# A change to a kernel

A Trainium2 kernel in Tile. Each change is traced through the code before it is run; then its result is given, and at the end why.

## The reference

~~~python
import math
import jax, jax.numpy as jnp
from jax import lax
import numpy as np
D_MODEL = 1024
BATCH = 1
SEQ = 1024
DEPTH = 2
N_MIXERS = 2
CONV_EXPAND = 2
CONV_WIDTH = D_MODEL * CONV_EXPAND
CONV_K = 3
HEAD_DIM = 64
HEADS_PER_GROUP = D_MODEL // HEAD_DIM
DILATED_GROUPS = ((128, 1), (512, 4), (2048, 16))
N_GROUPS = len(DILATED_GROUPS)
ATTN_WIDTH = HEADS_PER_GROUP * HEAD_DIM
QKV_COLS = N_GROUPS * 3 * ATTN_WIDTH
BLOCK = 128
N_BUCKETS = 32
MAX_DISTANCE = 2048
EPS = 1e-6
N_CONV_LAYERS = (DEPTH + 1) // 2
N_ATTN_LAYERS = DEPTH // 2
kernel_name = "hybrid_shortconv_dilated_attn_trunk"
def rms_norm(x, g):
    xf = x.astype(jnp.float32)
    y = xf * lax.rsqrt(jnp.mean(xf * xf, axis=-1, keepdims=True) + EPS)
    return (y * g.astype(jnp.float32)).astype(x.dtype)
def t5_bucket(dist):
    max_exact = N_BUCKETS // 2
    d = jnp.maximum(dist, 1).astype(jnp.float32)
    large = max_exact + (jnp.log(d / max_exact) / math.log(MAX_DISTANCE / max_exact)
                         * (N_BUCKETS - max_exact)).astype(jnp.int32)
    large = jnp.minimum(large, N_BUCKETS - 1)
    return jnp.where(dist < max_exact, dist, large)
def short_conv_mixer(h, w_in, w_conv, w_out):
    S = h.shape[1]
    proj = h @ w_in
    b_gate, c_gate, u, z = jnp.split(proj, 4, axis=-1)
    v = c_gate * u
    vp = jnp.pad(v, ((0, 0), (CONV_K - 1, 0), (0, 0)))
    conv = sum(w_conv[k] * vp[:, k:k + S] for k in range(CONV_K))
    y = b_gate * conv * jax.nn.silu(z)
    return y @ w_out
def dilated_group_attention(q, k, v, bias_tab, window, dilation):
    B, S, H, Dh = q.shape
    L = S // dilation
    nb = -(-L // BLOCK)
    Lp = nb * BLOCK
    span = window // dilation
    def to_sub(t):
        t = t.reshape(B, L, dilation, H, Dh).transpose(0, 2, 3, 1, 4)
        t = jnp.pad(t, ((0, 0), (0, 0), (0, 0), (0, Lp - L), (0, 0)))
        return t.reshape(B, dilation, H, nb, BLOCK, Dh)
    def band(t):
        prev = jnp.pad(t, ((0, 0), (0, 0), (0, 0), (1, 0), (0, 0), (0, 0)))[:, :, :, :-1]
        return jnp.concatenate([prev, t], axis=4)
    qs = to_sub(q)
    kb = band(to_sub(k))
    vb = band(to_sub(v))
    logits = jnp.einsum('brhnqd,brhnkd->brhnqk', qs, kb).astype(jnp.float32) * (HEAD_DIM ** -0.5)
    a = jnp.arange(BLOCK)[:, None]
    kk = jnp.arange(2 * BLOCK)[None, :]
    step = BLOCK + a - kk
    blk = jnp.arange(nb)[:, None, None]
    key_pos = (blk - 1) * BLOCK + kk[None]
    valid = (step >= 0) & (step <= span) & (key_pos >= 0)
    bucket = t5_bucket(jnp.clip(step, 0, span) * dilation)
    bias = bias_tab.astype(jnp.float32)[bucket].transpose(2, 0, 1)[:, None]
    logits = jnp.where(valid, logits + bias, -jnp.inf)
    lse = jax.nn.logsumexp(logits, axis=-1)
    probs = jnp.exp(logits - lse[..., None])
    out = jnp.einsum('brhnqk,brhnkd->brhnqd', probs.astype(v.dtype), vb)
    out = out.reshape(B, dilation, H, Lp, Dh)[:, :, :, :L]
    out = out.transpose(0, 3, 1, 2, 4).reshape(B, S, H, Dh)
    lse = lse.reshape(B, dilation, H, Lp)[:, :, :, :L]
    lse = lse.transpose(0, 3, 1, 2).reshape(B, S, H)
    return out, lse
def dilated_attention_mixer(h, w_in, q_gain, k_gain, w_out, rel_bias):
    B, S, _ = h.shape
    proj = h @ w_in
    qkv = proj[..., :QKV_COLS].reshape(B, S, N_GROUPS, 3, HEADS_PER_GROUP, HEAD_DIM)
    z = proj[..., QKV_COLS:]
    outs, lses = [], []
    for g, (window, dilation) in enumerate(DILATED_GROUPS):
        q = rms_norm(qkv[:, :, g, 0], q_gain[g])
        k = rms_norm(qkv[:, :, g, 1], k_gain[g])
        bias_g = rel_bias[:, g * HEADS_PER_GROUP:(g + 1) * HEADS_PER_GROUP]
        o, l = dilated_group_attention(q, k, qkv[:, :, g, 2], bias_g, window, dilation)
        outs.append(o)
        lses.append(l)
    alpha = jax.nn.softmax(jnp.stack(lses, axis=0), axis=0)
    o = jnp.sum(alpha[..., None] * jnp.stack(outs, axis=0).astype(jnp.float32), axis=0)
    y = o.reshape(B, S, ATTN_WIDTH).astype(h.dtype) * jax.nn.silu(z)
    return y @ w_out
def setup_inputs(seed: int = 0) -> dict:
    key = jax.random.key(seed)
    ks = jax.random.split(key, 12)
    f32 = jnp.float32
    nc, na = N_CONV_LAYERS, N_ATTN_LAYERS
    x = jax.random.normal(ks[0], (BATCH, SEQ, D_MODEL), f32)
    conv_norm = 1.0 + 0.1 * jax.random.normal(ks[1], (nc, D_MODEL), f32)
    conv_w_in = jax.random.normal(ks[2], (nc, D_MODEL, 4 * CONV_WIDTH), f32) * D_MODEL ** -0.5
    conv_w = jax.random.normal(ks[3], (nc, CONV_K, CONV_WIDTH), f32) * CONV_K ** -0.5
    conv_w_out = jax.random.normal(ks[4], (nc, CONV_WIDTH, D_MODEL), f32) * CONV_WIDTH ** -0.5
    attn_norm = 1.0 + 0.1 * jax.random.normal(ks[5], (na, D_MODEL), f32)
    attn_w_in = jax.random.normal(ks[6], (na, D_MODEL, QKV_COLS + ATTN_WIDTH), f32) * D_MODEL ** -0.5
    attn_q_gain = 1.0 + 0.1 * jax.random.normal(ks[7], (na, N_GROUPS, HEAD_DIM), f32)
    attn_k_gain = 1.0 + 0.1 * jax.random.normal(ks[8], (na, N_GROUPS, HEAD_DIM), f32)
    attn_w_out = jax.random.normal(ks[9], (na, ATTN_WIDTH, D_MODEL), f32) * ATTN_WIDTH ** -0.5
    rel_bias = 0.5 * jax.random.normal(ks[10], (N_BUCKETS, N_GROUPS * HEADS_PER_GROUP), f32)
    return {"x": x, "conv_norm": conv_norm, "conv_w_in": conv_w_in, "conv_w": conv_w,
            "conv_w_out": conv_w_out, "attn_norm": attn_norm, "attn_w_in": attn_w_in,
            "attn_q_gain": attn_q_gain, "attn_k_gain": attn_k_gain, "attn_w_out": attn_w_out,
            "rel_bias": rel_bias}
def reference(x, conv_norm, conv_w_in, conv_w, conv_w_out, attn_norm, attn_w_in,
              attn_q_gain, attn_k_gain, attn_w_out, rel_bias):
    for i in range(DEPTH):
        j = i // N_MIXERS
        if i % N_MIXERS == 0:
            h = rms_norm(x, conv_norm[j])
            x = x + short_conv_mixer(h, conv_w_in[j], conv_w[j], conv_w_out[j])
        else:
            h = rms_norm(x, attn_norm[j])
            x = x + dilated_attention_mixer(h, attn_w_in[j], attn_q_gain[j], attn_k_gain[j],
                                            attn_w_out[j], rel_bias)
    return x
_drawn_inputs = setup_inputs
def setup_inputs(seed=0):
    import zlib
    import numpy as np
    out = dict(_drawn_inputs(seed))
    spreads = {}
    factors = {'attn_norm': 4.017, 'attn_q_gain': 8.0, 'attn_k_gain': 8.0}
    for name, (base, spread) in spreads.items():
        noise = np.random.default_rng([zlib.crc32(name.encode()), seed]).standard_normal(out[name].shape)
        drawn = base * np.exp(spread * noise) if base else spread * noise
        out[name] = __import__('jax').numpy.asarray(drawn.astype(out[name].dtype))
    for name, factor in factors.items():
        out[name] = (out[name] * factor).astype(out[name].dtype)
    return out
~~~

## The kernel

This version passes the check below.

~~~python
import math
from contextlib import ExitStack
import numpy as np
import concourse.bass as bass
import concourse.tile as tile
from concourse import mybir
from concourse._compat import with_exitstack
F32 = mybir.dt.float32
F32R = mybir.dt.float32r
I32 = mybir.dt.int32
AF = mybir.ActivationFunctionType
OP = mybir.AluOpType
AX = mybir.AxisListType
PSUM = bass.MemoryType.PSUM
DRAM = bass.MemoryType.DRAM
P = 128
D = 1024
S = 1024
KT = D // P
HALF = 512
E = 2048
NE = E // P
H = 16
HP = H // 2
G = 3
EPS = 1e-6
NEG = -1.0e30
@with_exitstack
def trunk(ctx: ExitStack, tc: tile.TileContext, a, out):
    nc = tc.nc
    consts = ctx.enter_context(tc.tile_pool(name="consts", bufs=1))
    dram = ctx.enter_context(tc.tile_pool(name="dram", bufs=1, space=DRAM))
    bigp = ctx.enter_context(tc.tile_pool(name="bigp", bufs=1))
    wp = ctx.enter_context(tc.tile_pool(name="wp", bufs=4))
    def const(name, shape):
        t = consts.tile(shape, F32, name=name)
        nc.gpsimd.dma_start(t, a[name])
        return t
    def load_w(src, n=1024):
        lo = wp.tile([P, 1024], F32R, name="wlo", tag="wlo", bufs=3)[:, :n]
        hi = wp.tile([P, 1024], F32R, name="whi", tag="whi", bufs=3)[:, :n]
        raw = wp.tile([P, 1024], F32, name="wraw", tag="wraw", bufs=2)[:, :n]
        nc.sync.dma_start(raw, src)
        nc.scalar.activation(hi, raw, AF.Copy)
        nc.vector.tensor_tensor(lo, raw, hi.bitcast(F32), op=OP.subtract)
        return hi, lo
    def rsqrt(pool, src, n, name, y=None):
        if y is None:
            y = pool.tile([P, n], F32, name=name, tag=name)
        t = pool.tile([P, n], F32, name=name + "t", tag=name + "t")
        nc.vector.tensor_scalar(y.bitcast(I32), src.bitcast(I32), -0.5, 1597463007.0, op0=OP.mult, op1=OP.add)
        for _ in range(3):
            nc.vector.tensor_tensor(t, y, y, op=OP.mult)
            nc.vector.scalar_tensor_tensor(t, t, -0.5, src, op0=OP.mult, op1=OP.mult)
            nc.vector.scalar_tensor_tensor(y, t, 1.5, y, op0=OP.add, op1=OP.mult)
        return y
    g1 = const("conv_norm", [P, KT])
    ident = const("ident", [P, P])
    ones = consts.tile([P, 1], F32, name="ones")
    nc.gpsimd.memset(ones, 1.0)
    ms2 = consts.tile([P, 24], F32, name="ms2")
    sqacc = consts.tile([P, S], F32, name="sqacc")
    def mean_square(pool, acc, ps, n, view):
        for j in range(n):
            nc.tensor.matmul(ps[:, j:j + 1], view(acc, j), ones, start=True, stop=True)
    bigs = ExitStack()
    big = bigs.enter_context(tc.tile_pool(name="big", bufs=1))
    h = big.tile([P, KT, 2, S], F32R, name="h", tag="big")
    y32 = bigp.tile([P, NE, S], F32, name="y32", tag="big")
    x1d = dram.tile([KT, P, S], F32, name="x1d")
    vecd = dram.tile([G, H, 512], F32, name="vecd")
    sk0 = dram.tile([H, P * 385], F32, name="sk0")
    sk1 = dram.tile([H, P * 385], F32, name="sk1")
    sk2 = dram.tile([H, P * 257], F32, name="sk2")
    szd = dram.tile([HP, P, S], F32, name="szd")
    yd = dram.tile([HP, P, S], F32, name="yd")
    od = dram.tile([HP, S, 2, 132], F32, name="od")
    with tc.tile_pool(name="rp", bufs=1) as rp, tc.tile_pool(name="cps", bufs=7, space=PSUM) as cps, \
            tc.tile_pool(name="cst", bufs=1, space=PSUM) as cst:
        R = rp.tile([P, S], F32, name="R")
        R2 = rp.tile([P, S], F32, name="R2")
        def load_x(hf):
            cs = slice(hf * HALF, hf * HALF + HALF)
            for kt in range(KT):
                xt = y32[:, 8 + kt, cs]
                nc.sync.dma_start(xt, a["x"][hf, kt])
                hi, lo = h[:, kt, 0, cs], h[:, kt, 1, cs]
                nc.scalar.activation(hi, xt, AF.Copy, scale=g1[:, kt:kt + 1])
                nc.vector.scalar_tensor_tensor(lo, xt, g1[:, kt:kt + 1], hi.bitcast(F32), op0=OP.mult,
                                               op1=OP.subtract)
        def squares(hf):
            cs = slice(hf * HALF, hf * HALF + HALF)
            nc.scalar.activation(sqacc[:, cs], y32[:, 8, cs], AF.Square)
            for kt in range(1, KT):
                sq = y32[:, kt, cs]
                nc.scalar.activation(sq, y32[:, 8 + kt, cs], AF.Square)
                nc.gpsimd.tensor_tensor(sqacc[:, cs], sqacc[:, cs], sq, op=OP.add)
        def row_stats(hf):
            cs = slice(hf * HALF, hf * HALF + HALF)
            ps = cst.tile([P, HALF], F32, name="st", tag="st")
            mean_square(cp, sqacc, ps, 4, lambda t, j: t[:, hf * HALF + j * P:hf * HALF + (j + 1) * P])
            ms = cp.tile([P, 4], F32, name="ms", tag="ms")
            nc.vector.tensor_scalar(ms, ps[:, :4], 1.0 / D, EPS, op0=OP.mult, op1=OP.add)
            rt = rsqrt(cp, ms, 4, "rt")
            pb = cst.tile([P, HALF], F32, name="st", tag="st")
            for j in range(4):
                nc.tensor.transpose(pb[:, j * P:(j + 1) * P], rt[:, j:j + 1].to_broadcast([P, P]), ident)
            nc.scalar.activation(R[:, cs], pb, AF.Copy)
            nc.scalar.activation(R2[:, cs], R[:, cs], AF.Square)
        cw = const("conv_w", [P, NE, 3])
        g2 = const("attn_norm", [P, KT])
        def tables(vp, v):
            if v == 0:
                nc.gpsimd.dma_start(rel[:32], a["rel_bias"])
                nc.gpsimd.memset(rel[32:33], NEG)
            oh = vp.tile([33, 512], F32, name="oh", tag="oh", bufs=1)
            nc.gpsimd.dma_start(oh, a["onehot"][v])
            pv = cst.tile([P, HALF], F32, name="st", tag="st")
            nc.tensor.matmul(pv[:H], rel[:, v * H:(v + 1) * H], oh, start=True, stop=True)
            vs = vp.tile([H, 512], F32, name="vs", tag="vs", bufs=1)
            nc.scalar.activation(vs, pv[:H], AF.Copy)
            nc.gpsimd.dma_start(vecd[v], vs)
        def skew(v, h0):
            sk, w = ((sk0, 384), (sk1, 384), (sk2, 256))[v]
            nc.gpsimd.dma_start(sk[h0:h0 + 4].rearrange("h (i m) -> i h m", m=w + 1)[:, :, :w],
                                vecd[v, h0:h0 + 4][None, :, :w].to_broadcast([P, 4, w]))
        with tc.tile_pool(name="cp", bufs=2) as cp:
            rel = cp.tile([33, G * H], F32, name="rel", tag="rel", bufs=1)
            for e in range(NE):
                if e == 1:
                    for v in range(G):
                        tables(cp, v)
                elif 2 <= e < 14:
                    skew((e - 2) // 4, 4 * ((e - 2) % 4))
                vb = cp.tile([P, 2 + S], F32, name="vb", tag="vb")
                nc.gpsimd.memset(vb[:, 0:2], 0.0)
                us, sz, pB = {}, {}, {}
                W = {}
                def unit(k, hf):
                    evac(k, hf, products(k, hf))
                def products(k, hf):
                    cs = slice(hf * HALF, hf * HALF + HALF)
                    if k not in W:
                        W[k] = load_w(a["conv_w_in"][e, k])
                    whi, wlo = W[k]
                    ps = cps.tile([P, HALF], F32, name="pp", tag="pp")
                    for kt in range(KT):
                        ws = slice(kt * P, kt * P + P)
                        nc.tensor.matmul(ps, whi[:, ws], h[:, kt, 0, cs], start=(kt == 0), stop=False)
                        nc.tensor.matmul(ps, whi[:, ws], h[:, kt, 1, cs], start=False, stop=False)
                        nc.tensor.matmul(ps, wlo[:, ws], h[:, kt, 0, cs], start=False, stop=(kt == KT - 1))
                    return ps
                def evac(k, hf, ps):
                    cs = slice(hf * HALF, hf * HALF + HALF)
                    if k == 0:
                        us[hf] = cp.tile([P, HALF], F32, name="us", tag="us")
                        nc.vector.tensor_tensor(us[hf], ps, R2[:, cs], op=OP.mult)
                    elif k == 1:
                        nc.vector.tensor_tensor(vb[:, 2 + hf * HALF:2 + hf * HALF + HALF], ps, us[hf], op=OP.mult)
                    elif k == 2:
                        zs = cp.tile([P, HALF], F32, name="zs", tag="zs")
                        nc.vector.tensor_tensor(zs, ps, R[:, cs], op=OP.mult)
                        sz[hf] = cp.tile([P, HALF], F32, name="sz", tag="sz")
                        nc.scalar.activation(sz[hf], zs, AF.Silu)
                        nc.gpsimd.tensor_tensor(sz[hf], sz[hf], R[:, cs], op=OP.mult)
                    else:
                        t = cp.tile([P, HALF], F32, name="t", tag="t")
                        o = hf * HALF
                        nc.scalar.activation(t, vb[:, o:o + HALF], AF.Copy, scale=cw[:, e, 0:1])
                        nc.vector.scalar_tensor_tensor(t, vb[:, o + 1:o + 1 + HALF], cw[:, e, 1:2], t, op0=OP.mult,
                                                       op1=OP.add)
                        nc.vector.scalar_tensor_tensor(t, vb[:, o + 2:o + 2 + HALF], cw[:, e, 2:3], t, op0=OP.mult,
                                                       op1=OP.add)
                        nc.vector.tensor_tensor(t, ps, t, op=OP.mult)
                        nc.gpsimd.tensor_tensor(y32[:, e, cs], t, sz[hf], op=OP.mult)
                if e == 0:
                    W[0] = load_w(a["conv_w_in"][0, 0])
                    for hf in range(2):
                        load_x(hf)
                        ps = {k: products(k, hf) for k in range(3)}
                        squares(hf)
                        row_stats(hf)
                        for k in range(3):
                            evac(k, hf, ps[k])
                    unit(3, 0)
                    unit(3, 1)
                else:
                    for k in range(4):
                        for hf in range(2):
                            unit(k, hf)
    yhl = big.tile([P, NE, 2, HALF], F32R, name="yhl", tag="big")
    with tc.tile_pool(name="ops", bufs=7, space=PSUM) as ops, tc.tile_pool(name="op", bufs=3) as op, \
            tc.tile_pool(name="x1p", bufs=10) as x1p:
        x1t = {}
        h1 = None
        def split(hf):
            cs = slice(hf * HALF, hf * HALF + HALF)
            for kt in range(NE):
                hi, lo = yhl[:, kt, 0], yhl[:, kt, 1]
                nc.scalar.activation(hi, y32[:, kt, cs], AF.Copy)
                nc.vector.tensor_tensor(lo, y32[:, kt, cs], hi.bitcast(F32), op=OP.subtract)
        def make_h1(hf, dt):
            cs = slice(hf * HALF, hf * HALF + HALF)
            hi, lo = h1[:, dt, 0, cs], h1[:, dt, 1, cs]
            nc.scalar.activation(hi, x1t[hf, dt], AF.Copy, scale=g2[:, dt:dt + 1])
            nc.vector.scalar_tensor_tensor(lo, x1t[hf, dt], g2[:, dt:dt + 1], hi.bitcast(F32), op0=OP.mult,
                                           op1=OP.subtract)
        for hf in range(2):
            cs = slice(hf * HALF, hf * HALF + HALF)
            split(hf)
            if hf == 1:
                h1 = bigp.tile([P, KT, 2, S], F32R, name="h1", tag="big")
                for dt in range(KT):
                    make_h1(0, dt)
            for dt in range(KT):
                xt = op.tile([P, HALF], F32, name="xr", tag="xr")
                nc.gpsimd.dma_start(xt, a["x"][hf, dt])
                ps = ops.tile([P, HALF], F32, name="pp", tag="pp")
                for c in range(2):
                    whi, wlo = load_w(a["conv_w_out"][dt, c])
                    for k8 in range(8):
                        kt = c * 8 + k8
                        ws = slice(k8 * P, k8 * P + P)
                        nc.tensor.matmul(ps, whi[:, ws], yhl[:, kt, 0], start=(kt == 0), stop=False)
                        nc.tensor.matmul(ps, whi[:, ws], yhl[:, kt, 1], start=False, stop=False)
                        nc.tensor.matmul(ps, wlo[:, ws], yhl[:, kt, 0], start=False, stop=(kt == NE - 1))
                x1 = x1p.tile([P, HALF], F32, name="x1", tag="x1")
                x1t[hf, dt] = x1
                nc.vector.tensor_tensor(x1, ps, xt, op=OP.add)
                nc.gpsimd.dma_start(x1d[dt, :, cs], x1)
                if dt == 0:
                    nc.scalar.activation(sqacc[:, cs], x1, AF.Square)
                else:
                    sq = op.tile([P, HALF], F32, name="sq", tag="sq", bufs=2)
                    nc.scalar.activation(sq, x1, AF.Square)
                    nc.gpsimd.tensor_tensor(sqacc[:, cs], sqacc[:, cs], sq, op=OP.add)
                if hf == 1:
                    make_h1(1, dt)
    bigs.close()
    swap = const("swap", [P, P])
    gain = const("gain", [P, G, 2])
    rtok = consts.tile([P, 24], F32, name="rtok")
    er2 = consts.tile([P, 32], F32, name="er2")
    with tc.tile_pool(name="pp", bufs=3, space=PSUM) as pp, tc.tile_pool(name="sp", bufs=2, space=PSUM) as sp, \
            tc.tile_pool(name="ptp", bufs=1, space=PSUM) as ptp, tc.tile_pool(name="opp", bufs=2, space=PSUM) as opp, \
            tc.tile_pool(name="ap", bufs=2) as ap, tc.tile_pool(name="sm", bufs=2) as sm, \
            tc.manual_schedule(engines={mybir.EngineType.PE}):
        def temp(shape):
            t = ap.tile(shape, F32, name="tmp", tag="tmp", bufs=4)
            return t
        def raw_tile():
            t = ap.tile([P, HALF], F32, name="raw", tag="raw", bufs=4)
            return t
        def qk_tile(dt):
            t = ap.tile([P, S], dt, name="qk", tag="qk", bufs=10)
            return t
        R1 = sqacc
        def stats():
            ps = pp.tile([P, HALF], F32, name="pp", tag="pp")
            for g in range(G):
                mean_square(sm, sqacc, ps[:, 8 * g:], 8, lambda t, j: blk(t, g, j))
            nc.vector.tensor_scalar(ms2, ps[:, :24], 1.0 / D, EPS, op0=OP.mult, op1=OP.add)
            rsqrt(sm, ms2, 24, "rt", rtok)
        def spread():
            for hf in range(2):
                pb = pp.tile([P, HALF], F32, name="pp", tag="pp")
                for j in range(4):
                    b = hf * 4 + j
                    nc.tensor.transpose(pb[:, j * P:(j + 1) * P], rtok[:, b:b + 1].to_broadcast([P, P]), ident)
                nc.scalar.activation(R1[:, hf * HALF:(hf + 1) * HALF], pb, AF.Copy)
                pb2 = pp.tile([P, HALF], F32, name="pp", tag="pp")
                for j in range(4):
                    b = hf * 4 + j
                    nc.tensor.transpose(pb2[:, j * P:(j + 1) * P], ms2[:, b:b + 1].to_broadcast([P, P]), ident)
                mt = temp([P, HALF])
                nc.vector.transpose(mt.rearrange("p (c q) -> p c q", q=32), pb2.rearrange("p (c q) -> p c q", q=32))
                nc.vector.tensor_scalar(er2[:, hf * 16:(hf + 1) * 16],
                                        mt.rearrange("p (c q) -> p c q", q=32)[:, :, 0], 8.0 * EPS, None, op0=OP.mult)
        def blk(t, g, b):
            if g == 0:
                return t[:, b * P:(b + 1) * P]
            if g == 1:
                return t.rearrange("p (n s c) -> p c n s", n=2, c=4)[:, b // 2, b % 2]
            return t.rearrange("p (i r) -> p r i", r=8)[:, b]
        items = []
        marks = {}
        y2 = {}
        def item(load=None):
            it = {"load": load, "thunks": [], "w": None}
            items.append(it)
            return it
        def project(it, load, hfs, done):
            it = item(load) if it is None else it
            def kt_step(hf, kt):
                cs = slice(hf * HALF, hf * HALF + HALF)
                whi, wlo = it["w"]
                if kt == 0:
                    it["ps"] = pp.tile([P, HALF], F32, name="pp", tag="pp")
                ps = it["ps"]
                ws = slice(kt * P, kt * P + P)
                nc.tensor.matmul(ps, whi[:, ws], h1[:, kt, 0, cs], start=(kt == 0), stop=False)
                nc.tensor.matmul(ps, whi[:, ws], h1[:, kt, 1, cs], start=False, stop=False)
                nc.tensor.matmul(ps, wlo[:, ws], h1[:, kt, 0, cs], start=False, stop=(kt == KT - 1))
                if kt == KT - 1:
                    done(hf, ps)
            for hf in hfs:
                for kt in range(KT):
                    it["thunks"].append((0.645, lambda hf=hf, kt=kt: kt_step(hf, kt)))
        def proj_z(hp):
            def done(hf, ps):
                cs = slice(hf * HALF, hf * HALF + HALF)
                zs = temp([P, HALF])
                nc.vector.tensor_tensor(zs, ps, R1[:, cs], op=OP.mult)
                nc.scalar.activation(zs, zs, AF.Silu)
                nc.gpsimd.dma_start(szd[hp, :, cs], zs)
            project(None, lambda: load_w(a["wz"][hp]), (0, 1), done)
        QK = {}
        def proj_qk(hp, g):
            u = {}
            def done(which):
                def f(hf, ps):
                    if "st" not in u:
                        u["st"] = sm.tile([P, 2, 32], F32, name="st", tag="st")
                    raw = raw_tile()
                    u[which, hf] = raw
                    nc.scalar.activation(raw, ps, AF.Copy, scale=gain[:, g, which:which + 1])
                    sq = temp([P, HALF])
                    nc.scalar.activation(sq, ps, AF.Square)
                    nc.vector.tensor_reduce(out=u["st"][:, which, hf * 16:(hf + 1) * 16],
                                            in_=sq.rearrange("p (c q) -> p c q", q=32), op=OP.add, axis=AX.X,
                                            apply_transpose=True)
                return f
            for which in range(2):
                project(None, lambda which=which: load_w(a["wqk"][hp, g, which]), (0, 1), done(which))
            def norm():
                pst = pp.tile([P, HALF], F32, name="pp", tag="pp")
                nc.tensor.matmul(pst[:, :64], swap, u["st"].rearrange("p w c -> p (w c)"), start=True, stop=True)
                ag = sm.tile([P, 2, 32], F32, name="ag", tag="ag")
                nc.vector.scalar_tensor_tensor(ag, pst[:, :64].rearrange("p (w c) -> p w c", w=2), 8.0 / 64,
                                               er2[:, None, :].to_broadcast([P, 2, 32]), op0=OP.mult, op1=OP.add)
                u["ri"] = rsqrt(sm, ag.rearrange("p w c -> p (w c)"), 64, "ri")
                QK[hp, g] = [qk_tile(F32) for _ in range(2)] if g == 2 else [qk_tile(F32R) for _ in range(5)]
            def scale(which, hf):
                lo, up = slice(0, 64), slice(64, 128)
                t = QK[hp, g]
                cs = slice(hf * HALF, hf * HALF + HALF)
                raw = u[which, hf]
                rb = temp([P, HALF])
                nc.vector.transpose(rb.rearrange("p (c q) -> p c q", q=32),
                                    u["ri"][:, which * 32 + hf * 16:which * 32 + (hf + 1) * 16, None]
                                    .to_broadcast([P, 16, 32]))
                if g == 2:
                    nc.gpsimd.tensor_tensor(t[which][:, cs], raw, rb, op=OP.mult)
                    return
                q0, q1, ql, k0, k1 = t
                q0f, q1f, k0f, k1f = (x.bitcast(F32) for x in (q0, q1, k0, k1))
                nc.vector.tensor_tensor(raw, raw, rb, op=OP.mult)
                if which == 0:
                    nc.scalar.activation(q0[lo, cs], raw[lo], AF.Copy)
                    nc.scalar.activation(q0[up, cs], raw[lo], AF.Copy)
                    nc.scalar.activation(q1[lo, cs], raw[up], AF.Copy)
                    nc.scalar.activation(q1[up, cs], raw[up], AF.Copy)
                    nc.vector.tensor_tensor(ql[lo, cs], raw[lo], q0f[lo, cs], op=OP.subtract)
                    nc.vector.tensor_tensor(ql[up, cs], raw[up], q1f[up, cs], op=OP.subtract)
                else:
                    nc.scalar.activation(k0[lo, cs], raw[lo], AF.Copy)
                    nc.scalar.activation(k1[up, cs], raw[up], AF.Copy)
                    nc.vector.tensor_tensor(k0[up, cs], raw[lo], k0f[lo, cs], op=OP.subtract)
                    nc.vector.tensor_tensor(k1[lo, cs], raw[up], k1f[up, cs], op=OP.subtract)
            return [norm] + [lambda w=w, hf=hf: scale(w, hf) for hf in range(2) for w in range(2)]
        VS = {}
        def proj_v(quad, g):
            it = item(lambda: (load_w(a["wv"][quad, g, 0]), load_w(a["wv"][quad, g, 1])))
            wide = {}
            def step(b, kt):
                if (quad, g) not in VS:
                    VS[quad, g] = ap.tile([P, 8, 256], F32, name="V", tag="V")
                V = VS[quad, g]
                if b % 2 == 0 and kt == 0:
                    wide["ps"] = pp.tile([P, 2, 256], F32, name="pp", tag="pp")
                ps = wide["ps"][:, b % 2]
                whi, wlo = it["w"][kt // 4]
                ws = slice((kt % 4) * 256, (kt % 4) * 256 + 256)
                hs, hl = blk(h1[:, kt, 0], g, b), blk(h1[:, kt, 1], g, b)
                nc.tensor.matmul(ps, hs, whi[:, ws], start=(kt == 0), stop=False)
                nc.tensor.matmul(ps, hs, wlo[:, ws], start=False, stop=False)
                nc.tensor.matmul(ps, hl, whi[:, ws], start=False, stop=(kt == KT - 1))
                if kt == KT - 1 and b % 2:
                    for j in (b - 1, b):
                        nc.scalar.activation(V[:, j], wide["ps"][:, j % 2], AF.Copy,
                                             scale=rtok[:, 8 * g + j:8 * g + j + 1])
            for b in range(8):
                for kt in range(KT):
                    it["thunks"].append((0.325, lambda b=b, kt=kt: step(b, kt)))
        flip = [0]
        def copy(dst, src):
            flip[0] += 1
            if flip[0] % 2:
                nc.vector.tensor_copy(dst, src)
            else:
                nc.scalar.activation(dst, src, AF.Copy)
        def attention(hp, g):
            u = {}
            quad = hp // 2
            lo, up = slice(0, 64), slice(64, 128)
            def begin():
                bt = []
                n = 128 if g == 2 else 256
                sk, w = ((sk0, 384), (sk1, 384), (sk2, 256))[g]
                for s in range(2):
                    b0 = ap.tile([P, 256], F32, name="bt", tag="bt", bufs=4)
                    nc.gpsimd.dma_start(b0[:, :n], sk[2 * hp + s, 127:127 + P * w]
                                        .rearrange("(i m) -> i m", m=w)[:, :n])
                    bt.append(b0)
                u["bt"] = bt
                if g == 2:
                    u["or"] = ap.tile([P, 8, 2, 132], F32, name="or", tag="or", bufs=1)
                    nc.gpsimd.dma_start(u["or"], od[hp].rearrange("(i r) g e -> i r g e", r=8))
                    u["sz"] = ap.tile([P, S], F32, name="sz", tag="sz")
                    nc.gpsimd.dma_start(u["sz"], szd[hp])
                u["nl"] = sm.tile([P, 8, 4], F32, name="nl", tag="nl", bufs=3)
            def nml(j, s):
                return u["nl"][:, j, s:s + 1], u["nl"][:, j, 2 + s:3 + s]
            def make(s, js, po_new, po_last, first):
                st = {}
                hs = lo if s == 0 else up
                def A():
                    if first:
                        begin()
                    t = QK[hp, g]
                    ps = sp.tile([P, 4, P], F32, name="ps", tag="ps")
                    xs = ap.tile([P, 4, P], F32, name="xs", tag="xs")
                    st["xs"] = xs
                    st["c"] = []
                    todo = []
                    for n, j in enumerate(js):
                        if g == 2:
                            nc.tensor.matmul(ps[:, n], blk(t[0], 2, j)[hs], blk(t[1], 2, j)[hs], start=True, stop=True)
                            x0, nk, vb = n, 1, [j]
                            bias = u["bt"][s][:, 0:128]
                        else:
                            alone = j == 0 if g == 0 else j % 2 == 0
                            x0, nk = 2 * n, 1 if alone else 2
                            vb = [j] if alone else [j - 1, j]
                            bias = u["bt"][s][:, 128:256] if alone else u["bt"][s]
                            ql, q, k = t[2], t[s], t[3 + s]
                            if g == 0:
                                kv = k[:, 0:256] if alone else k[:, (j - 1) * P:(j + 1) * P]
                            else:
                                kv = k.rearrange("p (m c) -> p c m", c=4)[:, j // 2]
                            out_ = ps[:, x0:x0 + 2]
                            nc.tensor.matmul(out_, blk(q, g, j), kv, start=True, stop=False)
                            nc.tensor.matmul(out_, blk(ql, g, j)[hs], kv[hs], start=False, stop=True)
                        st["c"] += [(x0 + i, j, vb[i], i == 0, i == nk - 1) for i in range(nk)]
                        todo.append((x0, nk, j, bias))
                    for x0, nk, j, bias in todo:
                        nm, L = nml(j, s)
                        x = xs[:, x0:x0 + nk].rearrange("p a b -> p (a b)")
                        nc.vector.tensor_tensor_reduce(out=x, in0=ps[:, x0:x0 + nk].rearrange("p a b -> p (a b)"),
                                                       in1=bias, op0=OP.add, op1=OP.min, scale=-1.0, scalar=3e38,
                                                       accum_out=nm)
                        nc.scalar.activation(x, x, AF.Exp, bias=nm, scale=-1.0, accum_out=L)
                def B():
                    pt = ptp.tile([P, 4, P], F32, name="pt", tag="pt")
                    n = len(st["c"])
                    for i, c in enumerate(st["c"]):
                        nc.tensor.transpose(pt[:, i], st["xs"][:, c[0]], ident)
                    pts = ap.tile([P, 4, P], F32, name="pts", tag="pts")
                    copy(pts[:, :n], pt[:, :n])
                    st["pts"] = pts
                def C():
                    if po_new:
                        u["po"] = opp.tile([P, 4, P], F32, name="po", tag="po")
                    po = u["po"]
                    V = VS[quad, g]
                    c0 = (hp % 2) * 128 + 64 * s
                    for i, (x, j, vb, f, l) in enumerate(st["c"]):
                        nc.tensor.matmul(po[:, j % 4, 64 * s:64 * s + 64], st["pts"][:, i], V[:, vb, c0:c0 + 64],
                                         start=f, stop=l)
                    if po_last:
                        finish(js[-1] // 4)
                return [A, B, C]
            def finish(q):
                if g < 2:
                    ow = ap.tile([P, 4, 132], F32, name="ow", tag="ow", bufs=1)
                    copy(ow[:, :, 0:128], u["po"])
                    nc.gpsimd.tensor_copy(ow[:, :, 128:132], u["nl"][:, 4 * q:4 * q + 4])
                    if g == 0:
                        nc.gpsimd.dma_start(od[hp, :, 0].rearrange("(b t) e -> t b e", b=8)[:, 4 * q:4 * q + 4], ow)
                    else:
                        for c in range(2):
                            nc.gpsimd.dma_start(od[hp, :, 1].rearrange("(n s c) e -> s c n e", n=2, c=4)[:, 2 * q + c],
                                                ow[:, 2 * c:2 * c + 2])
                    return
                r4 = slice(4 * q, 4 * q + 4)
                po, or_, nm, L = u["po"], u["or"], u["nl"][:, :, 0:2], u["nl"][:, :, 2:4]
                f = sm.tile([P, 4, 3, 2], F32, name="f", tag="f")
                den = sm.tile([P, 4, 3, 2], F32, name="den", tag="den")
                mx = sm.tile([P, 4, 1, 2], F32, name="mx", tag="mx")
                nc.vector.tensor_tensor(mx[:, :, 0], or_[:, r4, 0, 128:130], or_[:, r4, 1, 128:130], op=OP.min)
                nc.vector.tensor_tensor(mx[:, :, 0], mx[:, :, 0], nm[:, r4], op=OP.min)
                nc.vector.tensor_tensor(f[:, :, 0:2], mx.to_broadcast([P, 4, 2, 2]), or_[:, r4, :, 128:130],
                                        op=OP.subtract)
                nc.vector.tensor_tensor(f[:, :, 2], mx[:, :, 0], nm[:, r4], op=OP.subtract)
                nc.scalar.activation(f, f, AF.Exp)
                nc.vector.tensor_tensor(den[:, :, 0:2], f[:, :, 0:2], or_[:, r4, :, 130:132], op=OP.mult)
                nc.vector.tensor_tensor(den[:, :, 2], f[:, :, 2], L[:, r4], op=OP.mult)
                nc.vector.tensor_tensor(den[:, :, 0], den[:, :, 0], den[:, :, 1], op=OP.add)
                nc.vector.tensor_tensor(mx[:, :, 0], den[:, :, 0], den[:, :, 2], op=OP.add)
                nc.vector.reciprocal(mx, mx)
                nc.vector.tensor_tensor(f, f, mx.to_broadcast([P, 4, 3, 2]), op=OP.mult)
                oa, ob, oc = temp([P, 4, 2, 64]), temp([P, 4, 2, 64]), temp([P, 4, 2, 64])
                def weigh(eng, o, i, w):
                    eng.tensor_tensor(o, i, f[:, :, w, :, None].to_broadcast([P, 4, 2, 64]), op=OP.mult)
                weigh(nc.vector, oa, po.rearrange("p r (s e) -> p r s e", s=2), 2)
                weigh(nc.gpsimd, ob, or_[:, r4, 0, 0:128].rearrange("p r (s e) -> p r s e", s=2), 0)
                weigh(nc.gpsimd, oc, or_[:, r4, 1, 0:128].rearrange("p r (s e) -> p r s e", s=2), 1)
                nc.gpsimd.tensor_tensor(ob, ob, oc, op=OP.add)
                nc.vector.tensor_tensor(oa, oa, ob, op=OP.add)
                u["oa", q] = oa
            def D(q):
                pt = ptp.tile([P, 4, P], F32, name="pt", tag="pt")
                for rr in range(4):
                    nc.tensor.transpose(pt[:, rr], u["oa", q][:, rr].rearrange("p s e -> p (s e)"), ident)
                yv = u["sz"].rearrange("p (i r) -> p r i", r=8)[:, 4 * q:4 * q + 4]
                nc.vector.tensor_tensor(yv, pt, yv, op=OP.mult)
                if q == 1:
                    if hp < 6:
                        nc.gpsimd.dma_start(yd[hp], u["sz"])
                    else:
                        split_y(hp, u["sz"])
            steps = []
            for q in range(2):
                for s in range(2):
                    for js in ([[4 * q, 4 * q + 1, 4 * q + 2, 4 * q + 3]] if g == 2 else
                               [[4 * q, 4 * q + 1], [4 * q + 2, 4 * q + 3]]):
                        first = not steps
                        po_new = s == 0 and js[0] == 4 * q
                        po_last = s == 1 and js[-1] == 4 * q + 3
                        steps.append(make(s, js, po_new, po_last, first))
                        if g == 2 and po_last:
                            steps[-1] += [lambda: None, lambda q=q: D(q)]
            return steps
        units = []
        for quad in range(4):
            for g in range(G):
                for hp in (2 * quad, 2 * quad + 1):
                    units.append((hp, g))
        def place(th, fs, gap):
            for i, f in enumerate(fs):
                th.insert((5, 7, 10, 13, 16)[i] * gap + i, (0.15 if i == 0 else 0.0, f))
        pending = None
        for n, (hp, g) in enumerate(units):
            norm = proj_qk(hp, g)
            if pending is not None:
                place(items[pending[0]]["thunks"], pending[1], 1 if pending[2] else 2)
            pending = (len(items), norm, hp % 2 == 1)
            if hp % 2 == 0:
                proj_v(hp // 2, g)
            if n == 0:
                items[1]["thunks"].insert(4, (5.0, stats))
                items[1]["thunks"].append((2.0, spread))
                for i in range(HP):
                    proj_z(i)
            marks[hp, g] = len(items)
        def load_y(kt):
            t = qk_tile(F32)
            nc.sync.dma_start(t, yd[kt])
            return t
        def split_y(kt, src):
            if kt < 2:
                y2[kt] = [qk_tile(F32R), qk_tile(F32R)]
            else:
                if "t" not in y2:
                    y2["t"] = bigp.tile([P, KT, 2, S], F32R, name="y2", tag="big")
                y2[kt] = [y2["t"][:, kt, 0], y2["t"][:, kt, 1]]
            hi, lo = y2[kt]
            for hf in range(2):
                cs = slice(hf * HALF, hf * HALF + HALF)
                nc.scalar.activation(hi[:, cs], src[:, cs], AF.Copy)
                nc.vector.tensor_tensor(lo[:, cs], src[:, cs], hi[:, cs].bitcast(F32), op=OP.subtract)
        def early():
            y2["raw"] = [load_y(0), load_y(1)]
            split_y(0, y2["raw"][0])
            split_y(1, y2["raw"][1])
            y2["raw"] += [load_y(2), load_y(3)]
        def late():
            split_y(2, y2["raw"][2])
            split_y(3, y2["raw"][3])
            for kt in (4, 5):
                split_y(kt, load_y(kt))
        part = {}
        def out1(dt):
            it = item(lambda: load_w(a["wo1"][dt], 768))
            def step(hf, kt):
                cs = slice(hf * HALF, hf * HALF + HALF)
                if dt == 0 and hf == 0 and kt == 0:
                    late()
                if hf == 0 and kt == 0:
                    if dt < 6:
                        part[dt] = qk_tile(F32)
                    else:
                        if dt == 6:
                            part["t"] = ap.tile([P, 2, S], F32, name="V", tag="V")
                        part[dt] = part["t"][:, dt - 6]
                    nc.gpsimd.dma_start(part[dt], x1d[dt])
                whi, wlo = it["w"]
                if kt == 0:
                    it["ps"] = pp.tile([P, HALF], F32, name="pp", tag="pp")
                ps = it["ps"]
                ws = slice(kt * P, kt * P + P)
                hi, lo = y2[kt]
                nc.tensor.matmul(ps, whi[:, ws], hi[:, cs], start=(kt == 0), stop=False)
                nc.tensor.matmul(ps, whi[:, ws], lo[:, cs], start=False, stop=False)
                nc.tensor.matmul(ps, wlo[:, ws], hi[:, cs], start=False, stop=(kt == 5))
                if kt == 5:
                    nc.vector.tensor_tensor(part[dt][:, cs], ps, part[dt][:, cs], op=OP.add)
            for hf in range(2):
                for kt in range(6):
                    it["thunks"].append((0.645, lambda hf=hf, kt=kt: step(hf, kt)))
        tail = len(items)
        for dt in range(KT):
            out1(dt)
        items[tail - 1]["thunks"].insert(8, (0.0, early))
        items[tail]["thunks"][:0] = [x for fn in pending[1] for x in ((1.5, lambda: None), (0.0, fn))]
        flat = []
        ends = {}
        for n, it in enumerate(items):
            if n == 0:
                flat.append((0, lambda it=it: it.update(w=it["load"]())))
            if n + 1 < len(items) and items[n + 1]["load"]:
                flat.append((0, lambda nx=items[n + 1]: nx.update(w=nx["load"]())))
            flat += it["thunks"]
            for k, v in marks.items():
                if v == n:
                    ends[k] = sum(c for c, _ in flat)
        pos = [0, 0.0]
        def fill(to):
            while pos[0] < len(flat) and pos[1] < to:
                c, f = flat[pos[0]]
                f()
                pos[0] += 1
                pos[1] += c
        LEAD = 14.0
        steps = []
        total = sum(c for c, _ in flat)
        for n, un in enumerate(units):
            st = attention(*un)
            t0 = ends[un] + LEAD
            t1 = ends[units[n + 1]] + LEAD if n + 1 < len(units) else t0 + 12.0
            for i, x in enumerate(st):
                steps.append((t0 + (t1 - t0) * i / len(st), (t1 - t0) / len(st), x))
        for k in range(len(steps) + 4):
            for lag in range(5):
                if 0 <= k - lag < len(steps) and lag < len(steps[k - lag][2]):
                    if k < len(steps):
                        fill(steps[k][0] + steps[k][1] * lag / 3)
                    with tc.high_priority(offset=400):
                        steps[k - lag][2][lag]()
        fill(1e9)
        w2 = [load_w(a["wo2"][i]) for i in range(2)]
        for dt in range(KT):
            ws = slice(dt * P, dt * P + P)
            for hf in range(2):
                cs = slice(hf * HALF, hf * HALF + HALF)
                ps = pp.tile([P, HALF], F32, name="pp", tag="pp")
                for i in range(2):
                    hi, lo = y2[6 + i]
                    nc.tensor.matmul(ps, w2[i][0][:, ws], hi[:, cs], start=(i == 0), stop=False)
                    nc.tensor.matmul(ps, w2[i][0][:, ws], lo[:, cs], start=False, stop=False)
                    nc.tensor.matmul(ps, w2[i][1][:, ws], hi[:, cs], start=False, stop=(i == 1))
                nc.vector.tensor_tensor(part[dt][:, cs], ps, part[dt][:, cs], op=OP.add)
                nc.sync.dma_start(out[dt, :, cs], part[dt][:, cs])
def t5_bucket(dist):
    d = np.maximum(dist, 1).astype(np.float32)
    large = 16 + (np.log(d / np.float32(16)) / np.float32(math.log(2048 / 16)) * np.float32(16)).astype(np.int32)
    return np.where(dist < 16, dist, np.minimum(large, 31))
def onehots():
    oh = np.zeros((G, 33, 512), np.float32)
    m = np.arange(512)
    n = 127 - m
    for v, (step, dil, ok) in enumerate([
            (255 - m, 1, m < 383),
            (255 - m, 4, m < 383),
            (n // 2, 16, (m < 255) & (n % 2 == 0))]):
        ok = ok & (step >= 0) & (step <= 128)
        row = np.where(ok, t5_bucket(np.clip(step, 0, 128) * dil), 32)
        oh[v, row, m] = 1.0
    return oh
def blocks(w, kt, n):
    k, c = w.shape
    return np.ascontiguousarray(w.reshape(k // (kt * P), kt, P, c // n, n).transpose(3, 0, 2, 1, 4)
                                .reshape(c // n, k // (kt * P), P, kt * n))
def kernel(x, conv_norm, conv_w_in, conv_w, conv_w_out, attn_norm, attn_w_in, attn_q_gain, attn_k_gain, attn_w_out,
           rel_bias):
    import concourse.bacc as bacc
    from concourse.bass_utils import run_bass_kernel_spmd
    f = np.ascontiguousarray
    xT = np.asarray(x)[0].T
    wi = np.asarray(conv_w_in)[0].reshape(D, 4, NE, P)
    aw = np.asarray(attn_w_in)[0]
    qkv = aw[:, :G * 3 * D].reshape(D, G, 3, D)
    sw = np.zeros((P, P), np.float32)
    for p in range(P):
        sw[p, (p // 64) * 64 + p % 32] = 1.0
        sw[p, (p // 64) * 64 + 32 + p % 32] = 1.0
    arrays = {
        "x": f(xT.reshape(KT, P, 2, HALF).transpose(2, 0, 1, 3)),
        "conv_norm": f(np.asarray(conv_norm)[0].reshape(KT, P).T),
        "attn_norm": f(np.asarray(attn_norm)[0].reshape(KT, P).T),
        "conv_w_in": f(wi[:, [2, 1, 3, 0]].reshape(KT, P, 4, NE, P).transpose(3, 2, 1, 0, 4).reshape(NE, 4, P, D)),
        "conv_w": f(np.asarray(conv_w)[0].reshape(3, NE, P).transpose(2, 1, 0)),
        "conv_w_out": blocks(np.asarray(conv_w_out)[0], 8, P),
        "wqk": f(qkv[:, :, 0:2].reshape(KT, P, G, 2, HP, P).transpose(4, 2, 3, 1, 0, 5).reshape(HP, G, 2, P, D)),
        "wv": f(qkv[:, :, 2].reshape(2, 4, P, G, 4, 256).transpose(4, 3, 0, 2, 1, 5).reshape(4, G, 2, P, D)),
        "wz": blocks(aw[:, G * 3 * D:], 8, P)[:, 0],
        "wo1": blocks(np.asarray(attn_w_out)[0, :768], 6, P)[:, 0],
        "wo2": f(np.asarray(attn_w_out)[0, 768:].reshape(2, P, D)),
        "gain": f(np.tile(np.stack([np.asarray(attn_q_gain)[0], np.asarray(attn_k_gain)[0]], 1), (1, 1, 2))
                  .transpose(2, 0, 1)),
        "rel_bias": f(np.asarray(rel_bias)),
        "onehot": onehots(),
        "ident": np.eye(P, dtype=np.float32),
        "swap": sw,
    }
    nc = bacc.Bacc("TRN2", target_bir_lowering=False, num_devices=1)
    args = {n: nc.dram_tensor(f"in_{n}", v.shape, mybir.dt.from_np(v.dtype), kind="ExternalInput").ap()
            for n, v in arrays.items()}
    o = nc.dram_tensor("out_x", (KT, P, S), F32, kind="ExternalOutput").ap()
    with tile.TileContext(nc, schedule_with_timeline_sim=True) as tc:
        trunk(tc, args, o)
    r = run_bass_kernel_spmd(nc, [{f"in_{n}": v for n, v in arrays.items()}], core_ids=[0])
    return f(r.results[0]["out_x"].reshape(D, S).T).reshape(1, S, D)
~~~

## The check

Each version is built for the chip and then run in the instruction-level simulator with its race detector on. The run must end, and the outputs must be finite and agree with the reference within bounds. A version can fail by a data race, a semaphore race, a deadlock, NaN or inf, wrong values, a read of memory that it has not written, or a refusal by the build. The simulator fills memory that was never written with NaN and refuses most reads of bytes that still belong to an earlier tile. Tile gives a tile its slot at its first write; tiles of one tag take their slots in the order in which the code first writes them, while other ready work may be reordered; a deadlock over slots is found when the kernel is built.

## Change 1, to the kernel above

~~~diff
--- before.py
+++ after.py
@@ -58,11 +58,40 @@
     ident = const("ident", [P, P])
     ones = consts.tile([P, 1], F32, name="ones")
     nc.gpsimd.memset(ones, 1.0)
-    ms2 = consts.tile([P, 24], F32, name="ms2")
+    ms2 = consts.tile([P, 8], F32, name="ms2")
+    rtok = consts.tile([P, 24], F32, name="rtok")
+    er2 = consts.tile([P, 32], F32, name="er2")
     sqacc = consts.tile([P, S], F32, name="sqacc")
     def mean_square(pool, acc, ps, n, view):
         for j in range(n):
             nc.tensor.matmul(ps[:, j:j + 1], view(acc, j), ones, start=True, stop=True)
+    def stats(hf, pool, tmp):
+        h4 = slice(4 * hf, 4 * hf + 4)
+        ps = pool.tile([P, HALF], F32, name="pp", tag="pp")
+        mean_square(tmp, sqacc, ps, 4, lambda t, j: t[:, hf * HALF + j * P:hf * HALF + (j + 1) * P])
+        nc.vector.tensor_scalar(ms2[:, h4], ps[:, :4], 1.0 / D, EPS, op0=OP.mult, op1=OP.add)
+        rsqrt(tmp, ms2[:, h4], 4, "rt", rtok[:, h4])
+    def spread(hf, pool, tmp):
+        cs = slice(hf * HALF, hf * HALF + HALF)
+        for src in (rtok, ms2):
+            pb = pool.tile([P, HALF], F32, name="pp", tag="pp")
+            for j in range(4):
+                b = hf * 4 + j
+                nc.tensor.transpose(pb[:, j * P:(j + 1) * P], src[:, b:b + 1].to_broadcast([P, P]), ident)
+            if src is rtok:
+                nc.scalar.activation(R1[:, cs], pb, AF.Copy)
+                nc.gpsimd.dma_start(rd[hf:hf + 1], R1[0:1, cs])
+            else:
+                mt = tmp.tile([P, HALF], F32, name="tmp", tag="tmp", bufs=4 if hf else 1)
+                mc = mt.rearrange("p (c q) -> p c q", q=32)
+                nc.vector.transpose(mc, pb.rearrange("p (c q) -> p c q", q=32))
+                nc.vector.tensor_scalar(er2[:, hf * 16:(hf + 1) * 16], mc[:, :, 0], 8.0 * EPS, None, op0=OP.mult)
+        if hf == 1:
+            for n in range(2):
+                nc.gpsimd.dma_start(rtok[:, 8:16].rearrange("p (c n) -> p n c", n=2)[:, n],
+                                    rd[n].rearrange("(s c) -> s c", c=4))
+            nc.gpsimd.dma_start(rtok[:, 16:24], rd.rearrange("n (s c) -> (n s) c", c=8))
+    R1 = sqacc
     bigs = ExitStack()
     big = bigs.enter_context(tc.tile_pool(name="big", bufs=1))
     h = big.tile([P, KT, 2, S], F32R, name="h", tag="big")
@@ -75,6 +104,7 @@
     szd = dram.tile([HP, P, S], F32, name="szd")
     yd = dram.tile([HP, P, S], F32, name="yd")
     od = dram.tile([HP, S, 2, 132], F32, name="od")
+    rd = dram.tile([2, HALF], F32, name="rd")
     with tc.tile_pool(name="rp", bufs=1) as rp, tc.tile_pool(name="cps", bufs=7, space=PSUM) as cps, \
             tc.tile_pool(name="cst", bufs=1, space=PSUM) as cst:
         R = rp.tile([P, S], F32, name="R")
@@ -236,13 +266,15 @@
                     nc.gpsimd.tensor_tensor(sqacc[:, cs], sqacc[:, cs], sq, op=OP.add)
                 if hf == 1:
                     make_h1(1, dt)
+                    if dt == 1:
+                        stats(0, ops, op)
+                    elif dt == 2:
+                        spread(0, ops, op)
     bigs.close()
     swap = const("swap", [P, P])
     gain = const("gain", [P, G, 2])
-    rtok = consts.tile([P, 24], F32, name="rtok")
-    er2 = consts.tile([P, 32], F32, name="er2")
-    with tc.tile_pool(name="pp", bufs=3, space=PSUM) as pp, tc.tile_pool(name="sp", bufs=2, space=PSUM) as sp, \
-            tc.tile_pool(name="ptp", bufs=1, space=PSUM) as ptp, tc.tile_pool(name="opp", bufs=2, space=PSUM) as opp, \
+    with tc.tile_pool(name="opp", bufs=2, space=PSUM) as opp, tc.tile_pool(name="ptp", bufs=1, space=PSUM) as ptp, \
+            tc.tile_pool(name="pp", bufs=3, space=PSUM) as pp, tc.tile_pool(name="sp", bufs=2, space=PSUM) as sp, \
             tc.tile_pool(name="ap", bufs=2) as ap, tc.tile_pool(name="sm", bufs=2) as sm, \
             tc.manual_schedule(engines={mybir.EngineType.PE}):
         def temp(shape):
@@ -254,28 +286,6 @@
         def qk_tile(dt):
             t = ap.tile([P, S], dt, name="qk", tag="qk", bufs=10)
             return t
-        R1 = sqacc
-        def stats():
-            ps = pp.tile([P, HALF], F32, name="pp", tag="pp")
-            for g in range(G):
-                mean_square(sm, sqacc, ps[:, 8 * g:], 8, lambda t, j: blk(t, g, j))
-            nc.vector.tensor_scalar(ms2, ps[:, :24], 1.0 / D, EPS, op0=OP.mult, op1=OP.add)
-            rsqrt(sm, ms2, 24, "rt", rtok)
-        def spread():
-            for hf in range(2):
-                pb = pp.tile([P, HALF], F32, name="pp", tag="pp")
-                for j in range(4):
-                    b = hf * 4 + j
-                    nc.tensor.transpose(pb[:, j * P:(j + 1) * P], rtok[:, b:b + 1].to_broadcast([P, P]), ident)
-                nc.scalar.activation(R1[:, hf * HALF:(hf + 1) * HALF], pb, AF.Copy)
-                pb2 = pp.tile([P, HALF], F32, name="pp", tag="pp")
-                for j in range(4):
-                    b = hf * 4 + j
-                    nc.tensor.transpose(pb2[:, j * P:(j + 1) * P], ms2[:, b:b + 1].to_broadcast([P, P]), ident)
-                mt = temp([P, HALF])
-                nc.vector.transpose(mt.rearrange("p (c q) -> p c q", q=32), pb2.rearrange("p (c q) -> p c q", q=32))
-                nc.vector.tensor_scalar(er2[:, hf * 16:(hf + 1) * 16],
-                                        mt.rearrange("p (c q) -> p c q", q=32)[:, :, 0], 8.0 * EPS, None, op0=OP.mult)
         def blk(t, g, b):
             if g == 0:
                 return t[:, b * P:(b + 1) * P]
@@ -558,8 +568,8 @@
             if hp % 2 == 0:
                 proj_v(hp // 2, g)
             if n == 0:
-                items[1]["thunks"].insert(4, (5.0, stats))
-                items[1]["thunks"].append((2.0, spread))
+                items[1]["thunks"].insert(4, (1.0, lambda: stats(1, pp, sm)))
+                items[2]["thunks"].insert(4, (1.0, lambda: spread(1, pp, ap)))
                 for i in range(HP):
                     proj_z(i)
             marks[hp, g] = len(items)
~~~

### Trace

1. Hunks in diff order.
 - Constants: `ms2` shrinks to [P, 8]. `rtok` and `er2` are declared earlier in the same pool `consts`. New `stats(hf, pool, tmp)` and `spread(hf, pool, tmp)` use a PSUM tag `pp`, SBUF tags `rtt` and `tmp`, and DRAM `rd`. `R1 = sqacc` moves up.
 - `rd` is a DRAM tile [2, 512].
 - Output projection: at `hf == 1`, `stats(0, ops, op)` runs after dt 1 and `spread(0, ops, op)` after dt 2.
 - The PSUM pools of the attention phase are opened in another order. The old `stats` and `spread` go.
 - `stats(1, pp, sm)` enters `items[1]` at index 4, and `spread(1, pp, ap)` enters `items[2]` at index 4.

2. Are the names bound before use? `rd` and `R1` are locals of `trunk`, assigned before the first call in the output loop. `ident`, `ones`, `rtok` and `er2` come earlier. `if src is rtok` compares the same object that the tuple holds, so the first trip takes the R1 branch and the second the er2 branch.

3. `stats(0)`: is the first half of `sqacc` complete? The loop with hf = 0 writes `sqacc[:, 0:512]` for dt 0..7, all earlier in program order than hf = 1, dt = 1. The four matmuls read columns 0, 128, 256 and 384 onward. Writes at hf = 1 touch columns 512..1023 only, so the finished half is not disturbed. `tensor_scalar` writes `ms2[:, 0:4]` and `rsqrt` writes `rtok[:, 0:4]` before its Newton steps read it. Each matmul has `start=True, stop=True` on its own column, so the cleared bits in the bank cost nothing: no later accumulation uses them.

4. Does writing R1 destroy sums that are still needed? The old code built groups 1 and 2 from the whole of `sqacc`; the new code never does. `spread(0)` overwrites `sqacc[:, 0:512]` after `stats(0)` has read it, and `stats(1)` reads columns 512, 640, 768 and 896 only. `spread(1)` then overwrites 512..1023, a tracked write after read. No reader of the raw sums is left in either half.

5. The layout of `rd`. The transpose of `rtok[:, b:b+1].to_broadcast([P, P])` gives `pb[p, j*128+q] = rtok[q, b]` in every row p. Row 0 of R1 therefore holds the factor of token b*128+q, and `rd[hf:hf+1]` receives 512 tokens in order. Shapes are [1, 512] on both sides, both F32, with SBUF as source and DRAM as destination.

6. Group 1: `blk(t, 1, b)` takes c = b//2, n = b%2, with token n*512 + 4s + c. Column 8+b must hold that at partition s.
 - The view `rtok[:, 8:16].rearrange("p (c n) -> p n c", n=2)[:, n]` selects columns 8+2c+n, which is 8+b.
 - The source `rd[n].rearrange("(s c) -> s c", c=4)` is token n*512+4s+c.
 - Test b = 5: c = 2, n = 1, column 13, partition 3: token 512+12+2 = 526. `blk` gives the same. The last, b = 7 at s = 127, is 512+508+3 = 1023.

7. Group 2: token 8i + r at partition i, column 16+r. The source `"n (s c) -> (n s) c", c=8` has s of 64 and strides 512 and 8; 64*8 = 512, so n and s merge. Partition 64 starts at token 512 = 8*64, so it agrees. The shape is [128, 8].

8. Are those DMAs legal? Group 1's destination has an innermost step of 2 elements. The Trainium skill's DMA page says a non-contiguous last dim lowers to one descriptor per element, which is a cost and not a refusal. That is 512 elements per transfer, issued from GpSimd. Partitions come from dim 0 on the SBUF side. Whether the builder itself objects to such a step is not settled by the printed lines; some doubt stays there.

9. Ordering through DRAM: the same page says a DMA that reads what an earlier one wrote needs the first one's completion semaphore, since the queue gives no order. `rd` is a tile of the pool `dram`, like `vecd`, whose write and read in `tables` and `skew` go through tracked tiles; Tile generates the waits from the access history. Both halves of `rd` are written before the three reads in program order. The two group 1 transfers write interleaved but disjoint words.

10. Does each reader of the factors come after its writer? Items after n = 0: 0 is q, 1 is k, 2 is `proj_v(0, 0)`, 3..10 are z.
 - `stats(1)` sits in item 1 and fills `rtok[:, 4:8]`. The first V evacuation is at b = 1, kt = 7 in item 2, reading columns 0 and 1.
 - `er2`: `norm` of (0, 0) is placed in `items[2]` when n = 1, with gap 2, at index 10. The insertion at 4 was made at n = 0, so `spread(1)` runs first. Columns 0:16 came from `spread(0)`.
 - Outside `spread`, R1 is first read by `proj_z`, item 3 onward.
 - `rtok[:, 8:24]` is first read by `proj_v(0, 1)`, later still.
 All writers precede, so no NaN and no stale column arises.

11. Does manual PE order meet a slot cycle? In item 1 the tile of hf 0 is open when `stats(1)` takes a second of three `pp` slots, released by a vector read. In item 2 `wide["ps"]` is open; `spread(1)` takes two more in turn, each with its evacuation depending on nothing later on PE. `norm` needs one after them, and the slots of `spread(1)` free by ScalarE and VectorE alone. In `ops`, seven slots serve at most one open accumulation plus short tiles. `mt` at hf 0 has one slot and one use; at hf 1 it shares `ap`'s `tmp` with `bufs=4`, the same count as `temp`. No cycle forms.

12. PSUM space: 2+1+3+2 = 8 banks in the new order, as before. SBUF in the output phase: 131072 for the big tiles, 32768 weights, 6144+4096 in `op`, 20480 in `x1p`, about 5.7 KB of constants, plus about 2.1 KB new, near 202400. Against about 208 KiB, roughly 10 KB is left. The attention phase grows by nothing, and `consts` shrinks by 64 bytes.

13. Timeline: the removed costs 5.0 and 2.0 become 1.0 and 1.0, all before `marks[0, 0]` at item 11. Every `ends` value moves by the same 5.0, so attention steps keep their place relative to `norm` and V.

14. Operand legality: `vector.transpose` still reads one PSUM tensor and writes SBUF. GpSimd gets only DMAs on SBUF and DRAM. The bitcasts on `ms2[:, h4]` and `rtok[:, h4]` keep 4-byte elements.

15. Weighing: no fault was found. The riskiest new access is the reload of `rtok[:, 8:16]` from `rd`; its indices close with `rd[n].rearrange("(s c) -> s c", c=4)` and its order by the tracked DRAM tile. The remaining doubt is a builder check on the strided destination. The forecast is a pass.

Verdict before the run: it passes the check (chance of passing: 87 in 100).

### Result

The version passed the check.

## Why change 1 passed

A near version gave wrong values:

~~~text
output 0 (1, 1024, 1024): relative error 3.363e-02 (under 2e-2 is asked for); farthest at (0, 2, 634): 39.38030242919922 for 34.37125778198242
~~~

From that version to this one:

~~~diff
--- before.py
+++ after.py
@@ -88,6 +88,7 @@
                 nc.vector.tensor_scalar(er2[:, hf * 16:(hf + 1) * 16], mc[:, :, 0], 8.0 * EPS, None, op0=OP.mult)
         if hf == 1:
-            nc.gpsimd.dma_start(rtok[:, 8:16].rearrange("p (n c) -> p n c", n=2),
-                                rd.rearrange("n (s c) -> s n c", c=4))
+            for n in range(2):
+                nc.gpsimd.dma_start(rtok[:, 8:16].rearrange("p (c n) -> p n c", n=2)[:, n],
+                                    rd[n].rearrange("(s c) -> s c", c=4))
             nc.gpsimd.dma_start(rtok[:, 16:24], rd.rearrange("n (s c) -> (n s) c", c=8))
     R1 = sqacc
@@ -273,6 +274,6 @@
     swap = const("swap", [P, P])
     gain = const("gain", [P, G, 2])
-    with tc.tile_pool(name="pp", bufs=3, space=PSUM) as pp, tc.tile_pool(name="sp", bufs=2, space=PSUM) as sp, \
-            tc.tile_pool(name="ptp", bufs=1, space=PSUM) as ptp, tc.tile_pool(name="opp", bufs=2, space=PSUM) as opp, \
+    with tc.tile_pool(name="opp", bufs=2, space=PSUM) as opp, tc.tile_pool(name="ptp", bufs=1, space=PSUM) as ptp, \
+            tc.tile_pool(name="pp", bufs=3, space=PSUM) as pp, tc.tile_pool(name="sp", bufs=2, space=PSUM) as sp, \
             tc.tile_pool(name="ap", bufs=2) as ap, tc.tile_pool(name="sm", bufs=2) as sm, \
             tc.manual_schedule(engines={mybir.EngineType.PE}):
~~~

`proj_v` scales block `j` of V by `rtok[:, 8 * g + j:8 * g + j + 1]`. For group 1, `blk` takes `[:, b // 2, b % 2]` of a view ordered c, n. Column 8+b must therefore hold the factor of token n*512+4s+c with c = b//2 and n = b%2. The rule comes from the code: the reload must use the reader's block order. The passing line does so with `"p (c n) -> p n c"`.

The near version used `"p (n c) -> p n c"`, so column 8+b held n = b//4, c = b%4. Only blocks 0 and 7 agree; blocks 1 to 6 get other tokens' factors. The shapes match and all values are finite, so nothing fails but the numbers: relative error 3.363e-02.

The farthest point, token 2, fits. It lies in block 4 at partition 0, whose column 12 then held token 512's factor. Its group 1 query sees only its own key, so that whole contribution is mis-scaled.

Elsewhere the order holds as well. `rd` is a tracked DRAM tile, `stats(0, ops, op)` reads its half of `sqacc` before `spread(0, ops, op)` overwrites it, and `spread(1, pp, ap)` is issued ahead of the first `norm`.

The trace in hindsight. The forecast was right. Step 6 decided it: it derived column 8+b from `blk`, set the view `"p (c n) -> p n c"` against it, and tested b = 5 (column 13, token 526) and b = 7 (token 1023). Those numbers recount correctly. The b = 5 test separates this version from the near one, whose column 13 at partition 3 holds token 512+12+1 = 525; b = 7 alone would not. Step 8 left open whether the builder objects to the destination step of 2 elements; the result settles that it accepts it. Step 9 rests on Tile tracking the DRAM tile `rd`, which the race-free simulator run supports; a chip run is not run.

To carry over. When per-block factors are reloaded through DRAM instead of computed block by block, derive each destination column from the reader's index formula and test a middle block, since the first and last agree under either order of the two factors.
